# A change to a kernel

A Trainium2 kernel in raw Bass. Each change is traced through the code before it is run; then its result is given, and at the end why.

## The inputs

From the reference program:

~~~python
D_MODEL = 2048
BATCH = 1
SEQ = 256
DEPTH = 2
HEAD_DIM = 128
MIX_WIDTH = 2048
Q_BLOCK = 128
ROPE_THETA = 10000.0
EPS = 1e-6
MASKED = -1e30
FORCED = 1e9
NSA_HEADS = 8
NSA_KV_GROUPS = 2
NSA_CMP_LEN = 32
NSA_CMP_STRIDE = 16
NSA_CMP_HIDDEN = 256
NSA_SEL_LEN = 64
NSA_SEL_TOPN = 16
NSA_WINDOW = 512
DIFF_HEADS = 4
DIFF_QK_DIM = 64
DIFF_V_DIM = 128
DSA_HEADS = 12
DSA_KV_HEADS = 4
IDX_HEADS = 16
IDX_DIM = 64
DSA_TOPK_MAX = 256
MEM_HEADS = 4
MEM_LEN = 256
EVEN_SPLITS = (
    NSA_HEADS * HEAD_DIM,
    6 * NSA_KV_GROUPS * HEAD_DIM,
    NSA_HEADS * 3,
    NSA_HEADS * HEAD_DIM,
    DIFF_HEADS * 2 * DIFF_QK_DIM,
    DIFF_HEADS * 2 * DIFF_QK_DIM,
    DIFF_HEADS * DIFF_V_DIM,
    DIFF_HEADS * DIFF_V_DIM,
    MEM_HEADS * HEAD_DIM,
    MEM_HEADS * HEAD_DIM,
)
EVEN_IN = sum(EVEN_SPLITS)
ODD_IN = sum(ODD_SPLITS)
DEPTH_2 = 1
POOL_WIDTH = 1024
POOL_WINDOWS = (2, 4, 8, 16)
POOL_GROUPS = len(POOL_WINDOWS)
POOL_GROUP = POOL_WIDTH // POOL_GROUPS
def setup_inputs(seed=0):
    out = dict(first_inputs(seed))
    for name, value in second_inputs(seed + 1).items():
        if name != "x":
            out[name + "_2"] = value
    return out
def setup_inputs(seed=0):
    import zlib
    import numpy as np
    out = dict(_drawn_inputs(seed))
    spreads = {}
    factors = {'norm_gain': 3.049,
     'mem_norm_gain': 8.0,
     'mem_qk_gain': 8.0,
     'nsa_qk_gain': 8.0,
     'diff_qk_gain': 5.539,
     'diff_lambda': 7.103,
     'diff_subln_gain': 6.381,
     'dsa_qk_gain': 8.0,
     'g_mix_2': 4.806,
     'g_cross_2': 8.0,
     'g_mem_2': 8.0,
     'g_ffn_2': 64.0,
     'g_final_2': 7.839}
    for name, (base, spread) in spreads.items():
        noise = np.random.default_rng([zlib.crc32(name.encode()), seed]).standard_normal(out[name].shape)
        drawn = base * np.exp(spread * noise) if base else spread * noise
        out[name] = __import__('jax').numpy.asarray(drawn.astype(out[name].dtype))
    for name, factor in factors.items():
        out[name] = (out[name] * factor).astype(out[name].dtype)
    return out
~~~

## The kernel

This version passes the check below. Parts that the changes do not touch are left out, as marked.

~~~python
import math
from contextlib import ExitStack
import concourse.bass as bass
from concourse import mybir
import numpy as np
F32 = mybir.dt.float32
F32R = mybir.dt.float32r
BF16 = mybir.dt.bfloat16
I32 = mybir.dt.int32
U32 = mybir.dt.uint32
ALU = mybir.AluOpType
ACT = mybir.ActivationFunctionType
AX = mybir.AxisListType.X
P = 128
D = 2048
S = 256
NT = S // P
# ... lines 18 to 22 left out
RAW = 4
RAW_AT = 4096 + 4 * (NT * D + KC * 2 * S)
# ... lines 25 to 33 left out
def tables():
    f = np.float32
    out = {}
    out["ident"] = np.eye(P, dtype=f)
# ... lines 38 to 51 left out
    inv2 = (f(500000.0) ** (-np.arange(0, 32, 2, dtype=f) / f(32))).astype(f)
    out["inv2"] = np.tile(inv2[None], (P, 1))
# ... lines 54 to 84 left out
def build_in(nc, A, out, ctx):
    def sb(name, shape, dt=F32):
        return ctx.enter_context(nc.sbuf_tensor(name, shape, dt))
    def sem(name):
        return ctx.enter_context(nc.semaphore(name))
    ps = ctx.enter_context(nc.psum_tensor("ps", [P, 8, 512], F32))
    sb("to_2048", [P, 480])
    x = sb("x", [P, NT, D])
    hT = sb("hT", [P, KC, 2, S], F32R)
    hT_hi, hT_lo = hT[:, :, 0], hT[:, :, 1]
    w_lo = sb("w_lo", [P, RAW, 2048], F32R)
    w_hi = sb("w_hi", [P, RAW, 2048], F32R)
    raw = nc.alloc_sbuf_tensor_at("raw", [P, RAW, 2048], F32, offset=RAW_AT)
# ... lines 98 to 102 left out
    ident = sb("ident", [P, P])
# ... lines 104 to 107 left out
    small = sb("small", [P, 256])
# ... lines 109 to 117 left out
    landed = [sem(f"landed{s}") for s in range(RAW)]
    hi_done = sem("hi_done")
    lo_done = sem("lo_done")
# ... lines 121 to 152 left out
    mem_in = sem("mem_in")
    mem_half = sem("mem_half")
# ... lines 155 to 171 left out
    row_in = [sem(f"row_in{b}") for b in range(3)]
    row_used = sem("row_used")
    x_away = sem("x_away")
    x_back = sem("x_back")
# ... lines 176 to 181 stand in the diff
    fin_r = sem("fin_r")
    x_in = sem("x_in")
    fin_in = sem("fin_in")
    fin_sum = sem("fin_sum")
# ... lines 186 to 216 left out
    class Gemm:
        def __init__(self, w, c0, c1, dst, step=COLS, order=(0, 1, 2, 3)):
# ... lines 219 to 223 left out
            self.adds = dst is None
# ... lines 225 to 231 left out
    class OutGemm:
        def __init__(self, w, parts, columns):
# ... lines 234 to 237 left out
            for j, c, _, _ in self.steps[0] + self.steps[1]:
# ... lines 239 to 243 left out
    Y = W(0, NT, D)
    M_PROJ = Y[:, :, 0:1024]
# ... lines 246 to 253 left out
    RAWT, WINDOWS = W(10240, 4, S), Y[:, :, 0:1024]
# ... lines 255 to 264 left out
    g_memkv = [None, None]
    g_m = [None, None]
    g_out = [None, None]
    g_memkv[0] = Gemm(part("mem_w_kv", 0), 0, 1024, ("split2", MKV, MV[0]))
    g_memkv[1] = Gemm(part("mem_w_kv", 1), 0, 1024, ("split2", MKV1, MV1))
# ... lines 270 to 322 left out
    class Turn:
        def __init__(self, blocks, split=False, dve_only=False):
            self.first, self.blocks, self.split = len(turn_counts) - 1, blocks, split
# ... lines 326 to 347 left out
        return Turn(blocks, split=True)
# ... lines 349 to 396 left out
    for t in range(NT):
        for h in range(4):
            bu.append(dict(tile=t, nk=t + 1, kind="diff", q=[BQT[:, 2 * h + i, t * P:(t + 1) * P] for i in range(2)],
                           k=[BKT[:, h], BKT[:, h]],
                           v=[(lambda c_, h=h: B_PROJ[:, c_, 1024 + h * DH:1024 + (h + 1) * DH])],
                           mask=causal, dst=Y[:, t, 1024 + h * DH:1024 + (h + 1) * DH], gate=None))
# ... lines 403 to 417 left out
    plan["y0a"] = row_turn(Y, None, (2, 3))
# ... lines 419 to 422 left out
    def nsa_units(kv, comp):
        return plain_units(8, lambda h: AQT[:, h], lambda h: AKT[:, 2 * kv + h // 4],
                           lambda h: (lambda c_: A_PROJ[:, c_, EA_KV + 768 + 512 * kv + (h // 4) * DH:
                                                        EA_KV + 768 + 512 * kv + (h // 4 + 1) * DH]),
                           lambda t, h: Y[:, t, h * DH:(h + 2) * DH], mask=causal, causal_keys=True, kind="gated",
# ... lines 428 to 432 left out
    plan["y0b"] = row_turn(Y, None, (0, 1))
# ... lines 434 to 440 left out
    plan["y1a"] = row_turn(Y, None, (3,))
# ... lines 442 to 446 left out
    plan["ac"] = Attention(plain_units(
        12, lambda h: CQT[:, h], lambda h: CKT[h // 3],
        lambda h: (lambda c_: C_PROJ[:, c_, 2048 + (h // 3) * DH:2048 + (h // 3 + 1) * DH]),
        lambda t, h: Y[:, t, h * DH:(h + 2) * DH], mask=mask2, causal_keys=True, kind="silued",
        gate=lambda t, h: [C_PROJ[:, t, 3664 + (h + i) * DH:3664 + (h + i + 1) * DH] for i in range(2)]))
    plan["y1b"] = row_turn(Y, None, (0, 1, 2))
# ... lines 453 to 456 left out
    plan["ad"] = Attention(plain_units(
        8, lambda h: DQT[:, h], lambda h: DKT[:, h],
        lambda h: (lambda c_: D_PROJ[:, c_, 3072 + h * DH:3072 + (h + 1) * DH]),
        lambda t, h: Y[:, t, h * DH:(h + 2) * DH], mask=mask2, causal_keys=True, kind="dilated"), aside=True)
    plan["y2"] = row_turn(Y, None, (2, 3), shift=8)
    plan["mem2"] = row_turn(Y, G_MEM2)
# ... lines 463 to 465 left out
    plan["ax"] = Attention(plain_units(
        4, lambda h: XQT[:, h], lambda h: XKT[:, h],
        lambda h: (lambda c_: XKV[:, c_, 512 + h * DH:512 + (h + 1) * DH]),
        lambda t, h: Y[:, t, h * DH:(h + 2) * DH]))
    plan["y3"] = row_turn(Y, None, (0,))
    plan["x4"] = row_turn(Y, G_FFN)
# ... lines 472 to 494 left out
    ROWS = [W(22912, D), W(18432, D), x[:, 1]]
    HROW, GROW = W(20864, D), W(22912, D)
    x_kept = nc.dram_tensor("x_kept", (P, D), F32, kind="Internal").ap()
# ... lines 498 to 533 left out
    LAM = W(11264, 4, 64)
    GFIN = W(16384, D)
    XG, XG1 = W(4096, 1024), W(8192, D)
    posi = sb("posi", [P, NT], I32)
    inv2 = sb("inv2", [P, 16])
# ... lines 539 to 553 stand in the diff
            sp.dma_start(dst, it.src).then_inc(landed[n % RAW], 16)
            if n == RAW - 1:
                for t in range(NT):
                    sp.dma_start(x[:, t], A["x"][0, t * P:(t + 1) * P]).then_inc(x_in, 16)
        uu = A["w_u_t"]
        vv = A["w_v_2"][0].rearrange("(r c) d -> c r d", c=E1)
        for n, (what, q) in enumerate(order):
            of = uu if what == "U" else vv
            for m in range(QTR):
                e = QTR * n + m
                sp.wait_ge(item_used, n_static + e - 4 if e >= 4 else n_static + e - 3)
                sp.dma_start(raw_e[:, e % 5], of[q * QTR + m]).then_inc(landed_e[e % 5], 16)
        for t in range(NT):
            sp.wait_ge(dve_out, t + 1)
            sp.dma_start(out[0, t * P:(t + 1) * P, 1024:2048], x[:, t, 1024:2048]).then_inc(out_done, 16)
# ... lines 569 to 579 left out
    class Steps:
# ... lines 581 to 589 left out
        def meet(self):
            self.arrive()
            self.wait_all()
        def arrive(self):
            self.phase += 1
            self.eng.drain().then_inc(over, 1)
        def wait_all(self):
            self.eng.wait_ge(over, 3 * self.phase)
        def begin(self, g):
            self.slot, self.base = -1, g if isinstance(g, int) else 4 * g.first
# ... lines 600 to 602 left out
        def meet_at(self, slot):
            self.arrive()
# ... lines 605 to 620 left out
        def side(self, program, n):
            if program is not None:
                self.slot = n - self.base
                next(program, None)
        def rest(self, program):
            self.slot = 10 ** 6
            for _ in program:
                pass
    @block.tensor
    def _(pe):
        st = Steps(pe, None)
        turns = {}
        def turn_pair(name):
            if name not in turns:
                turns[name] = [turn_steps(plan[name]), 0]
            steps, pair = turns[name]
            if name == "mem0":
                pe.wait_ge(mem_half, 32)
                if pair >= 2:
                    pe.wait_ge(mem_in, 32)
            if name == "x0":
                pe.wait_ge(x_in, 32)
            if name == "mem2":
                pe.wait_ge(mem_in, 64)
            if name == "y0a" and pair == 0:
                pe.wait_ge(o_used, plan["ab"].first + len(plan["ab"].units))
            if name == "y0a" and pair == 0:
                st.take()
            if name == "y0b":
                pe.wait_ge(gated, 2 + pair)
            if name == "y1b":
                pe.wait_ge(o_used, plan["ac"].first + 6 + 2 * pair + 2)
            if name in ("x1", "x2"):
                pe.wait_ge(evac_dve, g_out[name == "x2"].dve0 + 4 + pair + 1)
            if name == "x3":
                pe.wait_ge(evac_dve, g_out2.dve0 + 8)
            if name == "y2" and pair == 0:
                attended(plan["ad"])
            next(steps)
            turns[name][1] += 1
        def gemm(g, side=None, turned=None, turning=None):
            n_full = sum(w == g.step for w in g.widths)
            def group(i, q, width, turned=None, turning=None, order=(0, 1, 2, 3)):
                par = (g.first + q) % 2
# ... lines 665 to 673 stand in the diff
                            hi, lo = hT_hi[:, c, t * P:(t + 1) * P], hT_lo[:, c, t * P:(t + 1) * P]
                            wh = w_hi[:, j, k * width:(k + 1) * width]
                            wl = w_lo[:, j, k * width:(k + 1) * width]
                            pe.matmul(o, hi, wh, start=(j + k == 0), stop=False)
# ... lines 678 to 684 stand in the diff
                    if side is not None:
                        st.side(side, 4 * (g.first + i) + j)
            def emptied(i):
                if not isinstance(i, int) or g.dve0 + i - 1 > 0:
                    if not g.adds:
                        pe.wait_ge(evac_act, i + (g.act0 - 1))
                    pe.wait_ge(evac_dve, i + (g.dve0 - 1))
            pairs = n_full // 2 if n_full >= 4 and side is None and not turned and not turning else 0
# ... lines 693 to 707 left out
        def out_part(g, p, rows=None, ahead=0, turning=None, side=None, after=None):
            first, sum0, steps = g.part(p)
            for _ in range(ahead):
                turn_pair(rows)
# ... lines 712 to 714 left out
            for m, (j, c, begins, ends) in enumerate(steps):
# ... lines 716 to 721 left out
                if g is g_out2 and p == 0:
                    pe.wait_ge(mix_lo, 4 * j + 4)
                pe.wait_ge(lo_done, n + 1)
                for k in range(4):
                    for t in range(NT):
                        o = ps[:, 2 * ((g.first + n_sum) % 2) + t, :]
                        hi, lo = hT_hi[:, 4 * j + k, t * P:(t + 1) * P], hT_lo[:, 4 * j + k, t * P:(t + 1) * P]
                        wh, wl = w_hi[:, n % RAW, k * COLS:(k + 1) * COLS], w_lo[:, n % RAW, k * COLS:(k + 1) * COLS]
# ... lines 730 to 734 left out
                if ahead and m == 0 and len(g.parts[p]) > ahead:
                    turn_pair(rows)
                if turning and m in turning[1]:
                    turn_pair(turning[0])
                st.side(side, n)
        def turn(T):
            for _ in turn_steps(T):
                pass
        def turn_steps(T):
            for b, (srcs, outs) in enumerate(T.blocks):
# ... lines 745 to 751 left out
                for i, s in enumerate(srcs):
                    rows, w = s.shape[0], s.shape[-1]
                    mm = pe.transpose(ps[0:w, 4 + n % 4, i * P:i * P + rows], s, ident[0:rows, 0:rows])
# ... lines 755 to 757 left out
        def scores(n):
# ... lines 759 to 762 left out
            for i in range(2):
                o = ps[:, u["bank"], i * w:(i + 1) * w]
                if u["mask"] is not None:
# ... lines 766 to 773 left out
        def attend(T):
            for _ in attend_steps(T):
                pass
        def attend_steps(T, started=None):
# ... lines 778 to 784 left out
            for r in range(N + 1):
# ... lines 786 to 788 left out
                if r < N:
# ... lines 790 to 799 left out
                    for i in range(len(u["v"])):
                        for c in range(u["nk"]):
                            mm = pe.transpose(ps[:, pt, m * P:(m + 1) * P],
                                              PB[:, n % 2, i, c * P:(c + 1) * P], ident[:])
# ... lines 804 to 841 left out
        def qk_phases():
            for _ in range(3):
                st.meet()
        def cmp_gemm(side):
            for j in range(2):
                pe.wait_ge(evac_act, cmp_act0 - 1 + j)
                pe.wait_ge(evac_dve, cmp_dve0 - 1 + j)
                for q in range(4):
                    n = 4 * cmp_first + 4 * j + q
                    pe.wait_ge(lo_done, n + 1)
                    pe.wait_ge(blk_lo, 4 * j + q + 1)
                    for l in range(8):
                        o = ps[0:32, 2 * ((cmp_first + j) % 2), 0:CMP_HID]
                        hi, lo = c_hi[:, q % 2, l * 32:l * 32 + 32], c_lo[:, q % 2, l * 32:l * 32 + 32]
                        wh = w_hi[:, n % RAW, l * CMP_HID:(l + 1) * CMP_HID]
                        wl = w_lo[:, n % RAW, l * CMP_HID:(l + 1) * CMP_HID]
# ... lines 858 to 863 left out
        def first_side():
# ... lines 865 to 869 left out
            yield from turn_steps(plan["raw"])
# ... lines 871 to 905 left out
        def compressed(r):
            if r == 5:
                pe.wait_ge(comp_soft, 2)
                for t in range(NT):
                    mm = pe.transpose(ps[:, 1, t * P:(t + 1) * P], PC[:, t], ident[:])
# ... lines 911 to 961 left out
        def index_side():
# ... lines 963 to 970 left out
            for v in range(16):
                t, b = v // 8, v % 8
                if v >= 2:
                    pe.wait_ge(relu_done, v - 1)
                for i in range(2):
                    mm = pe.matmul(ps[:, 4 + v % 2, i * S:(i + 1) * S], IQT[:, b, t * P:(t + 1) * P], IKZ[:, i],
                                   start=(i == 0), stop=True, skip_group_check=True)
# ... lines 978 to 986 stand in the diff
        st.begin(g_m[0])
        gemm(g_m[0], side, turned="x0")
        st.rest(side)
        side = first_side()
# ... lines 991 to 999 left out
        for r, _ in enumerate(attend_steps(plan["as"], compressed_scores)):
# ... lines 1001 to 1019 left out
        gemm(g_in2, side, turned="x2")
# ... lines 1021 to 1023 left out
        gemm(g_xk, turned="mem2")
# ... lines 1025 to 1027 left out
        gemm(g_xq, side, turned="x3")
        st.rest(side)
        st.meet()
        turn(plan["xq"])
        st.meet()
        attend(plan["ax"])
        st.meet()
        turn(plan["y3"])
        st.meet()
        for j in range(4):
            n = 4 * co_first + j
            pe.wait_ge(lo_done, n + 1)
            for t in range(NT):
# ... lines 1041 to 1043 left out
                for k in range(4):
                    hi, lo = hT_hi[:, k, t * P:(t + 1) * P], hT_lo[:, k, t * P:(t + 1) * P]
                    wh, wl = w_hi[:, n % RAW, k * 512:(k + 1) * 512], w_lo[:, n % RAW, k * 512:(k + 1) * 512]
# ... lines 1047 to 1050 left out
        def scaled_pair(q):
            pe.wait_ge(rows_act, q + 1)
            pe.wait_ge(rows_dve, q + 1)
            turn_pair("x4")
# ... lines 1055 to 1071 left out
        for g in range(4):
# ... lines 1073 to 1075 left out
            for j in range(4):
                n = 4 * (pq_first + g) + j
                pe.wait_ge(lo_done, n + 1)
                if g == 0:
                    pe.wait_ge(turn_dve, turn_counts[plan["x4"].first + 2 * j + 2][1])
                for k in range(4):
                    for c in range(4):
# ... lines 1083 to 1087 left out
                        pe.matmul(o, w_hi[:, n % RAW, a:a + P], hT_hi[:, kc], start=first, stop=False,
                                  skip_group_check=True)
                        pe.matmul(o, w_hi[:, n % RAW, a:a + P], hT_lo[:, kc], start=False, stop=False,
                                  skip_group_check=True)
                        mm = pe.matmul(o, w_lo[:, n % RAW, a:a + P], hT_hi[:, kc], start=False, stop=last,
# ... lines 1093 to 1101 left out
        st.meet()
        def activations(i, s, q):
            e = u_first[q] - n_static + 4 * i + s
            pe.wait_ge(lo_done, 4 * i + (u_first[q] + s + 1))
# ... lines 1106 to 1127 left out
        def outputs(i, s, q, first, last):
            e = v_first[q] - n_static + 4 * i + s
            pe.wait_ge(lo_done, 4 * i + (v_first[q] + s + 1))
# ... lines 1131 to 1192 left out
    def sm(a, n=1):
        return small[:, a:a + n]
# ... lines 1195 to 1204 left out
    J_sub = head_jobs(Y, 1024, 4, DH, 2, 0.8, False)
# ... lines 1206 to 1215 left out
    def _(act):
        st = Steps(act, act_step)
# ... lines 1218 to 1220 left out
        def load(dst, src):
            act.dma_start(dst, src).then_inc(late_in, 16)
            late[0] += 16
        def loaded():
            act.wait_ge(late_in, late[0])
        def split(q, s, size):
            e = 4 * q + s - n_static if isinstance(q, int) else -1
            if e >= 0:
                act.wait_ge(item_used, n_static + e - 2)
                act.wait_ge(landed_e[e % 5], 16 * (e // 5) + 16)
                act.activation(hi_e[:, e % 3], raw_e[:, e % 5], ACT.Copy).then_inc(hi_done, 1)
                return
            act.wait_ge(landed[s], 16 * q + 16)
            act.activation(w_hi[:, s, 0:size], raw[:, s, 0:size], ACT.Copy).then_inc(hi_done, 1)
        deferred = []
        def settle():
            if deferred:
                n = deferred.pop() + 2
                split(n // 4, n % 4, items[n].size if n < n_static else 2048)
        def ahead(n, last=False):
# ... lines 1241 to 1245 left out
            split(n // 4, n % 4, items[n].size if n < n_static else 2048)
        turns = {}
        def turn_pair(name):
            if name not in turns:
                turns[name] = turn_steps(plan[name])
            next(turns[name])
        def gemm(g, side=None, turned=None, turning=None, rows=None):
            def evac(i):
# ... lines 1254 to 1256 left out
                par, w = (g.first + i) % 2, g.widths[i]
                dst = g.dst[1 + i][:, 0, 0:w] if isinstance(g.dst, tuple) else g.dst[:, 0, i * g.step:i * g.step + w]
                act.wait_ge(norm_r, norms[0])
                act.activation(dst, ps[:, 2 * par, 0:w], ACT.Copy, scale=sm(NR)).then_inc(evac_act, 1)
# ... lines 1261 to 1267 stand in the diff
                    if j == 1 and i > 0:
                        evac(i - 1)
                    if i == len(g.widths) - 1 and j == 3:
                        evac(i)
                    if turning and i == len(g.widths) - 1 and j in turning[1]:
                        turn_pair(turning[0])
                    st.side(side, 4 * (g.first + i) + j)
        def out_part(g, p, rows=None, fore=0, turning=None, side=None):
            first, sum0, steps = g.part(p)
            for _ in range(fore):
                turn_pair(rows)
            if rows == "y2":
                for t in range(NT):
                    act.dma_start(Y[:, t], A["mem_2"][t * P:(t + 1) * P]).then_inc(mem_in, 16)
            for m in range(len(steps)):
                ahead(first + m, m == len(steps) - 1)
                if fore and m == 0 and len(g.parts[p]) > fore:
                    turn_pair(rows)
                if turning and m in turning[1]:
                    turn_pair(turning[0])
                st.side(side, first + m)
        def norm_part(rows, slot, short):
            for t in range(NT):
                if slot == (0 if short else 1 + t):
                    act.activation(Y[:, t], rows[:, t], ACT.Square, accum_out=sm(NSUM + t)).then_inc(norm_sum, 1)
# ... lines 1293 to 1296 left out
        def turn(T):
            for _ in turn_steps(T):
                pass
        def turn_steps(T):
            for b, (srcs, outs) in enumerate(T.blocks):
                n = T.first + b
                if T.split:
                    act.wait_ge(turn_ready, n + 1)
                    for hi, lo, (c0, c1), gain in outs:
                        act.activation(hi, ps[:, 4 + n % 4, c0:c1], ACT.Copy,
                                       scale=1.0 if gain is None else gain).then_inc(turn_act, 1)
                elif n % 2 == 0:
                    act.wait_ge(turn_ready, n + 1)
                    for dst, (r0, r1), (c0, c1), scale in outs:
# ... lines 1311 to 1313 left out
                        act.activation(dst, src, ACT.Copy, scale=scale or 1.0).then_inc(turn_act, 1)
                if b % 2 == 1:
                    yield
        def attend(T):
            for _ in attend_steps(T):
                pass
        def attend_steps(T):
            N = len(T.units)
            lag = 2 if T.aside and T.rework else 1
            for r in range(N + lag):
# ... lines 1324 to 1334 left out
                if r >= lag:
# ... lines 1336 to 1342 left out
                    act.activation(PTB[:, n % 2, 0:m], ps[:, pt, 0:m * P].rearrange("p (m q) -> p m q", m=m),
                                   ACT.Copy).then_inc(pt_ready, 1)
                yield
        def squares(jobs, sq=SQ):
            for j, (src, n, dh, *_, where) in enumerate(jobs):
# ... lines 1348 to 1357 left out
        def qk(jobs, tables=(), mid=None, end=None):
            for _ in squares(jobs):
                pass
            loaded()
            st.meet()
            for dst, src in tables:
                load(dst, src)
# ... lines 1365 to 1368 left out
            loaded()
            st.meet()
            if end:
                end()
            st.meet()
        def silu(ap):
            act.activation(ap, ap, ACT.Silu)
        def gain_rows(pairs):
            for slot, ap in pairs:
                load(gsm[:, slot, 0:ap.shape[-1]], ap.partition_broadcast(P))
        def keys_side():
# ... lines 1380 to 1385 stand in the diff
            act.activation(sm(SS, tot), sm(SS, tot), ACT.Sqrt)
            yield from st.pair_at(AT_MK_HEADS)
            yield from st.pair_at(AT_MK_TURN)
            yield from st.until(AT_MK_TURN + 1)
            yield from turn_steps(plan["mk0"])
# ... lines 1391 to 1394 left out
        def odd_loads():
            act.wait_ge(gated, 3)
            load(MK[1], mk_kept)
            yield
            load(MV[1], mv_kept)
            yield
            gain_rows([(3, A["mem_qk_gain"][1, 0])])
            yield
            gain_rows([(0, A["dsa_qk_gain"][0, 0])])
            yield
            gain_rows([(1, A["dsa_qk_gain"][0, 1])])
            yield
            load(ROPE64_IN, A["rope64"])
        def memory_side(l):
            loaded()
# ... lines 1410 to 1415 left out
            if l == 0:
                for kept, src in ((mk_kept, MK1), (mv_kept, MV1)):
                    act.dma_start(kept, src).then_inc(kv_out, 16)
                gain_rows([(0, A["diff_qk_gain"][0, 0]), (1, A["diff_qk_gain"][0, 1]), (2, A["nsa_qk_gain"][0, 2])])
                load(LAM.rearrange("p a b -> p (a b)"),
                     A["diff_lambda"][0].rearrange("a b -> (a b)").partition_broadcast(P))
                load(ROPE64, A["rope64"])
                load(ROPE_A, A["rope128"])
                load(PET, A["pe_t"])
                load(W2, A["cmp_w2"])
                load(ROPE_C, A["rope_cmp"])
                load(VIS, A["cmp_vis"])
            yield from st.pair_at(AT_MEM_HEADS)
            silu(M_PROJ[:, :, 512:1024])
            loaded()
            yield from st.pair_at(AT_MEM_TURN)
            if l == 0:
                gain_rows([(3, A["nsa_qk_gain"][0, 3])])
# ... lines 1434 to 1437 left out
        def block(m):
            if m >= 2:
                act.wait_ge(item_used, 4 * cmp_first + m - 1)
            act.activation(c_hi[:, m % 2], WINDOWS[:, m // 4, m % 4 * S:(m % 4 + 1) * S], ACT.Copy).then_inc(blk_hi, 1)
        def first_side():
# ... lines 1443 to 1445 left out
            yield from turn_steps(plan["raw"])
            loaded()
# ... lines 1448 to 1465 left out
            gain_rows([(2, A["diff_subln_gain"][0])])
# ... lines 1467 to 1470 left out
            gain_rows([(j, A["nsa_qk_gain"][0, j]) for j in range(2)])
# ... lines 1472 to 1495 left out
            loaded()
# ... lines 1497 to 1504 left out
            loaded()
# ... lines 1506 to 1537 left out
        def compressed(r):
# ... lines 1539 to 1541 left out
            if r == 6:
                act.wait_ge(comp_mm, 2)
                act.activation(PCT, ps[:, 1, 0:2 * P].rearrange("p (t k) -> p t k", t=NT), ACT.Copy
                               ).then_inc(comp_turned, 1)
        def pool_loads():
            load(WPOOL.rearrange("p (g c) e -> p g c e", g=4),
                 A["w_pool_2"][0].rearrange("g (c p) e -> p g c e", p=P))
            yield
            load(POOLM, A["pool"].rearrange("p s g t -> p (s g) t"))
            yield
            load(sm(176, 8), A["pool_scale_2"])
# ... lines 1553 to 1556 left out
            load(inv2[:], A["inv2"])
        def pool_side():
            yield from st.until(AT_ANGLES - 1)
            loaded()
# ... lines 1561 to 1566 left out
            for b in range(2):
                act.activation(MIXT[:, 2 * b:2 * b + 2], ps[:, 4 + b, :].rearrange("p (a t) -> p a t", a=2), ACT.Copy)
            load(COUNT, A["dil_count"])
            load(W(16896, NT, S), A["dil_mask"])
            yield from st.until(AT_DQ - 1)
            loaded()
# ... lines 1573 to 1580 left out
            for c in range(8):
                act.wait_ge(mix_ready, c // 2 + 1)
                act.activation(hT_hi[:, c], ps[:, 4 + c // 2, (c % 2) * S:(c % 2 + 1) * S], ACT.Copy,
# ... lines 1584 to 1586 left out
        def index_side():
            yield from memory_side(1)
            yield from st.until(AT_ROPE - 1)
            loaded()
# ... lines 1591 to 1612 left out
            load(ROPE_IN, A["rope128"])
# ... lines 1614 to 1616 left out
            loaded()
# ... lines 1618 to 1620 left out
            act.activation(sm(SS, tot), sm(SS, tot), ACT.Sqrt)
            yield from st.pair_at(AT_HEADS)
            yield from st.until(AT_C_SILU)
            act.wait_ge(evac_act, g_cz.act0 + 3)
            act.wait_ge(evac_dve, g_cz.dve0 + 3)
# ... lines 1626 to 1643 stand in the diff
        side = keys_side()
        st.begin(g_m[0])
        gemm(g_m[0], side, turned="x0", rows=x)
        st.rest(side)
        side = first_side()
# ... lines 1649 to 1666 left out
        for r, _ in enumerate(attend_steps(plan["as"])):
# ... lines 1668 to 1684 left out
        gemm(g_in2, side, turned="x2", rows=x)
# ... lines 1686 to 1688 left out
        gemm(g_xk, turned="mem2", rows=Y)
# ... lines 1690 to 1692 left out
        gemm(g_xq, side, turned="x3", rows=x)
        st.rest(side)
        st.meet()
        turn(plan["xq"])
        st.meet()
        attend(plan["ax"])
        st.meet()
        turn(plan["y3"])
        st.meet()
        load(IOTA, A["iota"])
        load(GROW, A["ffn_row"].partition_broadcast(P))
        for j in range(2):
            load(SKN[:, j], A["sub_keys"][j])
        def squared(j):
            act.wait_ge(evac_dve, co_dve0 + j + 1)
            for t in range(NT):
                act.activation(Y[:, t, j * 512:(j + 1) * 512], x[:, t, j * 512:(j + 1) * 512], ACT.Square,
# ... lines 1710 to 1716 left out
        loaded()
# ... lines 1718 to 1721 left out
        def scale_rows(q):
            act.activation(Y[:, 0, q * 512:(q + 1) * 512], x[:, 0, q * 512:(q + 1) * 512], ACT.Copy, scale=sm(NR)
                           ).then_inc(rows_act, 1)
        for q in range(4):
            scale_rows(q)
            if q in (1, 2):
                turn_pair("x4")
        settle()
        turn_pair("x4")
        def pq_evac(g):
            act.wait_ge(item_used, 4 * (pq_first + g) + 4)
            act.activation(PQT[:, 4 * g:4 * g + 2], ps[:, 2 * (g % 2), :].rearrange("p (a t) -> p a t", a=2),
                           ACT.Copy).then_inc(evac_act, 1)
        def take_scores(g):
            act.wait_ge(key_ready, 2 * g + 1)
            act.activation(SC[:, 0, 4 * g:4 * g + 4], ps[:, 4 + 2 * g % 4, :].rearrange("p (a t) -> p a t", a=4),
                           ACT.Copy).then_inc(key_act, 1)
        for g in range(4):
            for j in range(4):
                ahead(4 * (pq_first + g) + j, g == 3 and j == 3)
                if g + j == 0:
                    turn_pair("x4")
# ... lines 1744 to 1752 left out
        st.meet()
# ... lines 1754 to 1757 left out
        def u_split(i, s, q):
            split(i + (u_first[q] // 4 + (s + 2) // 4), (s + 2) % 4, 2048)
        def keep(i, s):
            act.wait_ge(gate_used, 4 * i + (s + 3))
            act.wait_ge(gates_out[s % 2], 32 * i + 16 * (s // 2 + 1))
            act.activation(STAGE[:, s % 2].rearrange("p (e t) -> p e t", t=TG),
                           ps[:, 2 + 2 * (s % 2):4 + 2 * (s % 2), :].rearrange("p a (t e) -> p e (a t)", t=TG // 2)[:, QTR:E1],
                           ACT.Copy).then_inc(kept, 1)
# ... lines 1766 to 1773 left out
        def high(i, s, q):
            if not isinstance(i, int) or 4 * i + s >= 4 or q > LASTU:
                act.wait_ge(item_used, 4 * i + (v_first[q] + s - 3))
            if q > LASTU and isinstance(i, int) and i + s == 0:
                act.wait_ge(weighed, PIECES + 2 * QTR)
            if q == 0 and isinstance(i, int) and i + s == 0:
                act.wait_ge(gate_used, 2 + STEPS)
            act.activation(C[s][:, 0:SD], CTS[q % 2][:, bass.ds(4 * i + s, 1)].rearrange("p a t -> p (a t)"),
                           ACT.Copy).then_inc(c_hi_done, 1)
        def u_part(q):
# ... lines 1784 to 1796 left out
            for s in range(RAW):
                if q == 0 and s == RAW - 2:
# ... lines 1799 to 1801 left out
                    act.activation(IOTA_B, IOTA.unsqueeze(2).broadcast_to([P, P, 2]), ACT.Copy).then_inc(paired, 1)
# ... lines 1803 to 1813 left out
        for pair, keys in ((E1B, E1T), (E2B, E2T)):
            act.activation(pair, keys[:, 0:SD].rearrange("p (u j) -> p u j", j=2), ACT.Copy).then_inc(paired, 1)
# ... lines 1816 to 1821 left out
        for q in range(PARTS):
            def v_step(i, s, last=False):
# ... lines 1824 to 1827 left out
                if not (last and s >= 2 and q == PARTS - 1):
                    split(i + (v_first[q] // 4 + (s + 2) // 4), (s + 2) % 4, 2048)
# ... lines 1830 to 1864 left out
        def left(t, src):
            act.wait_ge(fin_r, t + 1)
            act.activation(x[:, t, 0:1024], src, ACT.Copy, scale=sm(136 + t)).then_inc(act_out, 1)
# ... lines 1868 to 1889 left out
    def _(pool):
# ... lines 1891 to 1922 left out
    def _(dve):
        st = Steps(dve, dve_step)
# ... lines 1925 to 1928 left out
        def split(q, s, size):
            dve.wait_ge(hi_done, 4 * q + (s + 1))
            e = 4 * q + s - n_static if isinstance(q, int) else -1
            if e >= 0:
                dve.tensor_tensor(lo_e[:, e % 5], raw_e[:, e % 5], hi_e[:, e % 3].bitcast(F32),
                                  ALU.subtract).then_inc(lo_done, 1)
                return
            dve.tensor_tensor(w_lo[:, s, 0:size], raw[:, s, 0:size], w_hi[:, s, 0:size].bitcast(F32),
                              ALU.subtract).then_inc(lo_done, 1)
        deferred = []
        def settle():
            if deferred:
                n = deferred.pop() + 2
                split(n // 4, n % 4, items[n].size if n < n_static else 2048)
        def ahead(n, last=False):
# ... lines 1944 to 1948 left out
            split(n // 4, n % 4, items[n].size if n < n_static else 2048)
        turns = {}
        def turn_pair(name):
            if name not in turns:
                turns[name] = turn_steps(plan[name])
            next(turns[name])
        def gemm(g, side=None, turned=None, turning=None, normed=False):
            def evac(i):
# ... lines 1957 to 1961 left out
                        e = dve.tensor_tensor(xs, xs, ps[:, 2 * par + t, 0:w], ALU.add)
                else:
                    dst = g.dst[1 + i][:, 1, 0:w] if isinstance(g.dst, tuple) else g.dst[:, 1, i * g.step:i * g.step + w]
                    e = dve.tensor_scalar(dst, ps[:, 2 * par + 1, 0:w], sm(NR + 1), None, ALU.mult)
                e.then_inc(evac_dve, 1)
# ... lines 1967 to 1973 stand in the diff
                    if j == 1 and i > 0:
                        evac(i - 1)
                    if i == len(g.widths) - 1 and j == 3:
                        evac(i)
                    if turning and i == len(g.widths) - 1 and j in turning[1]:
                        turn_pair(turning[0])
                    st.side(side, 4 * (g.first + i) + j)
        def out_part(g, p, rows=None, fore=0, turning=None, side=None):
# ... lines 1982 to 1989 left out
            for _ in range(fore):
                turn_pair(rows)
            for m in range(len(steps)):
# ... lines 1993 to 1998 left out
                if fore and m == 0 and len(g.parts[p]) > fore:
                    turn_pair(rows)
                if turning and m in turning[1]:
                    turn_pair(turning[0])
                st.side(side, first + m)
        def norm_part(slot, short):
            if slot == (1 if short else 3):
                norms[0] += 1
                dve.wait_ge(norm_sum, 2 * norms[0])
                dve.tensor_scalar(sm(NSUM, 2), sm(NSUM, 2), 1.0 / D, EPS, ALU.mult, ALU.add).then_inc(norm_var, 1)
# ... lines 2009 to 2012 left out
        def turn(T):
            for _ in turn_steps(T):
                pass
        def turn_steps(T):
            for b, (srcs, outs) in enumerate(T.blocks):
                n = T.first + b
                if T.split:
                    for m, (hi, lo, (c0, c1), gain) in enumerate(outs):
                        dve.wait_ge(turn_act, turn_counts[n + 1][0])
                        src = ps[:, 4 + n % 4, c0:c1]
                        if gain is None:
                            dve.tensor_tensor(lo, src, hi.bitcast(F32), ALU.subtract).then_inc(turn_dve, 1)
                        else:
                            dve.scalar_tensor_tensor(out=lo, in0=src, scalar=gain, in1=hi.bitcast(F32),
                                                     op0=ALU.mult, op1=ALU.subtract).then_inc(turn_dve, 1)
# ... lines 2028 to 2039 left out
        def attend(T):
            for _ in attend_steps(T):
# ... lines 2042 to 2101 left out
        def rotate(*args):
            for _ in rotate_steps(*args):
                pass
        def rotate_steps(src, dst, n, dh, C, Sn, r=None, rows=P, ta=TA, tb=TB_):
            half = dh // 2
            if r is not None:
# ... lines 2108 to 2112 left out
            nc_ = hv(W(ta, n * dh)[0:rows], n) if r is None else dst
# ... lines 2114 to 2230 left out
        def block(m):
            dve.wait_ge(blk_hi, m + 1)
            dve.tensor_tensor(c_lo[:, m % 2], WINDOWS[:, m // 4, m % 4 * S:(m % 4 + 1) * S], c_hi[:, m % 2].bitcast(F32),
                              ALU.subtract).then_inc(blk_lo, 1)
# ... lines 2235 to 2238 left out
            yield from turn_steps(plan["raw"])
# ... lines 2240 to 2310 left out
        def compressed(r):
# ... lines 2312 to 2332 left out
            if r in (9, 10, 12, 13):
# ... lines 2334 to 2336 left out
                for h in range(4 * g, 4 * g + 4):
                    y = Y[:, t, h * P:(h + 1) * P]
# ... lines 2339 to 2345 left out
            if r in (15, 17, 18):
                t, cols = ((0, (0, 1024)), None, (1, (0, 512)), (1, (512, 1024)))[r - 15]
                dve.wait_ge(o_used, plan["as"].first + r - 2)
                y = Y[:, t, cols[0]:cols[1]]
                dve.tensor_tensor(y, y, A_PROJ[:, t, EA_Z + cols[0]:EA_Z + cols[1]], ALU.mult).then_inc(gated, 1)
        def rotate_part(c0):
            for t in range(NT):
# ... lines 2353 to 2361 left out
                dve.tensor_tensor(x1, r[0], r[1], ALU.subtract)
                done(dve.tensor_tensor(x2, r[2], r[3], ALU.add))
        def pool_side():
# ... lines 2365 to 2369 left out
            for t in range(NT):
                e = dve.tensor_scalar(ang[:, t], inv2[:], sm(184 + t), None, ALU.mult)
# ... lines 2372 to 2410 left out
            for c in range(8):
                dve.wait_ge(mix_hi, c - c % 2 + 2)
                dve.scalar_tensor_tensor(out=hT_lo[:, c], in0=ps[:, 4 + c // 2, (c % 2) * S:(c % 2 + 1) * S],
                                         scalar=sm(176 + c), in1=hT_hi[:, c].bitcast(F32), op0=ALU.mult,
                                         op1=ALU.subtract).then_inc(mix_lo, 1)
# ... lines 2416 to 2475 left out
                done(dve.tensor_scalar(a[t], a[t], TAKEN / 2, MASKED, ALU.is_gt, ALU.mult))
                done(dve.tensor_tensor(mask2[:, t], a[t], causal[:, t], ALU.min))
            yield from heads
            st.hand()
# ... lines 2480 to 2487 stand in the diff
        dve.wait_ge(const_in, 32)
        dve.tensor_copy(causal[:], W(SCR, NT, S))
        done(dve.tensor_copy(identb[:], W(SCR + 1024, P)))
        gemm(g_memkv[1], turning=("x0", (0, 1, 2)))
# ... lines 2492 to 2508 left out
        for r, _ in enumerate(attend_steps(plan["as"])):
# ... lines 2510 to 2525 left out
        gemm(g_in2, side, turned="x2", normed=True)
# ... lines 2527 to 2529 left out
        gemm(g_xk, turned="mem2", normed=True)
# ... lines 2531 to 2533 left out
        gemm(g_xq, side, turned="x3", normed=True)
        st.rest(side)
        st.meet()
        turn(plan["xq"])
        st.meet()
        attend(plan["ax"])
        st.meet()
        turn(plan["y3"])
        st.meet()
# ... lines 2543 to 2552 left out
        dve.tensor_scalar(sm(NSUM, 2), sm(NSUM, 2), 1.0 / D, EPS, ALU.mult, ALU.add).then_inc(norm_var, 1)
# ... lines 2554 to 2556 left out
        def scale_rows(q):
            dve.tensor_scalar(Y[:, 1, q * 512:(q + 1) * 512], x[:, 1, q * 512:(q + 1) * 512], sm(NR + 1), None, ALU.mult
                              ).then_inc(rows_dve, 1)
        for q in range(4):
            scale_rows(q)
            if q in (1, 2):
                turn_pair("x4")
        settle()
        turn_pair("x4")
# ... lines 2566 to 2586 left out
        def choose():
# ... lines 2588 to 2611 left out
            done(dve.tensor_scalar(by_8, by_8, 1.0, 1.0, ALU.max, ALU.subtract))
            done(dve.scalar_tensor_tensor(out=by_8, in0=by_4, scalar=6.0, in1=by_8, op0=ALU.subtract, op1=ALU.max))
            done(dve.scalar_tensor_tensor(out=by_8, in0=place, scalar=48.0, in1=by_8, op0=ALU.subtract, op1=ALU.max))
# ... lines 2615 to 2621 left out
            dve.tensor_tensor(RANKB[:, 1].rearrange("p t h k -> p (t h k)"), place, by_4, ALU.subtract)
# ... lines 2623 to 2690 left out
        for _ in choosing:
# ... lines 2692 to 2833 left out
        def variance(t):
            dve.wait_ge(fin_sum, 4 * t + 4)
            done(dve.tensor_reduce(sm(136 + t), sm(128 + 4 * t, 4), AX, ALU.add))
            dve.tensor_scalar(sm(136 + t), sm(136 + t), 1.0 / D, EPS, ALU.mult, ALU.add).then_inc(fin_var, 1)
# ... lines 2838 to 2913 left out
~~~

## The check

Each version is built for the chip and then run in the instruction-level simulator with its race detector on. The run must end, and the outputs must be finite and agree with the reference within bounds. A version can fail by a data race, a semaphore race, a deadlock, NaN or inf, wrong values, a read of memory that it has not written, or a refusal by the build. The simulator fills memory that was never written with NaN and refuses most reads of bytes that still belong to an earlier tile. The race detector takes semaphore waits and drains, with what follows from them, as order. Queue order serves between TensorE's matmuls and transposes, except in the row-tile case below; on another engine it does not order a compute instruction's write after an earlier compute instruction's read, whatever the distance. It also counts as data races, when nothing orders them, two engines on one PSUM bank and 32-partition quadrant, reads included; two matmuls from different row tiles of one tiling mode into one bank and quadrant; and two Pool instructions in which different Q7 cores both read or both write the same 16 partitions, the cores being counted from each operand's start partition. A wait on an engine's compute instruction covers its earlier compute instructions. Most reads of SBUF or PSUM bytes last written under another tensor's name are refused, padding included.

## Change 1, to the kernel above

~~~diff
--- before.py
+++ after.py
@@ -176,6 +176,9 @@
     row_gelu = sem("row_gelu")
     row_c = sem("row_c")
     joined = sem("joined")
+    half_hi = sem("half_hi")
+    half_lo = sem("half_lo")
+    ident_in = sem("ident_in")
     gated = sem("gated")
     fin_g = sem("fin_g")
     fin_mul = sem("fin_mul")
@@ -539,15 +542,13 @@
     block = ctx.enter_context(nc.Block())
     @block.sync
     def _(sp):
-        for c, landing in ((0, mem_half), (D // 2, mem_in)):
-            for t in range(NT):
-                sp.dma_start(Y[:, t, c:c + D // 2], A["mem"][t * P:(t + 1) * P, c:c + D // 2]).then_inc(landing, 16)
+        for t in range(NT):
+            sp.dma_start(Y[:, t, 0:D // 2], A["mem"][t * P:(t + 1) * P, 0:D // 2]).then_inc(mem_half, 16)
         for n in range(n_static):
             it = items[n]
-            if n == 0:
-                sp.wait_ge(mem_half, 32)
-            if n == 2:
-                sp.wait_ge(mem_in, 32)
+            if n == 1:
+                for t in range(NT):
+                    sp.dma_start(Y[:, t, D // 2:D], A["mem"][t * P:(t + 1) * P, D // 2:D]).then_inc(mem_in, 16)
             if n >= RAW:
                 sp.wait_ge(item_used, n - RAW + 1)
             dst = raw[:, n % RAW, 0:it.size]
@@ -665,9 +666,15 @@
                 for j in range(4):
                     if turned:
                         pe.wait_ge(turn_dve, turn_counts[plan[turned].first + 2 * j + 2][1])
-                    pe.wait_ge(lo_done, 4 * i + (4 * g.first + j + 1))
+                    opening = g is g_memkv[0] and isinstance(i, int) and i + j == 0
+                    if opening:
+                        pe.wait_ge(half_lo, 1)
+                    else:
+                        pe.wait_ge(lo_done, 4 * i + (4 * g.first + j + 1))
                     n = 4 * g.first + j
                     for k in range(4):
+                        if opening and k == 2:
+                            pe.wait_ge(lo_done, 1)
                         c = 4 * order[j] + k
                         for t in range(NT):
                             o = ps[:, 2 * par + t, 0:width]
@@ -678,7 +685,7 @@
                             pe.matmul(o, hi, wl, start=False, stop=False)
                             mm = pe.matmul(o, lo, wh, start=False, stop=(j == 3 and k == 3))
                     mm.then_inc(item_used, 1)
-                    if turned and j == 0:
+                    if turned and (j == 0 or turned == "mem0" and j == 1):
                         turn_pair(turned)
                     if turning and j in turning[1]:
                         turn_pair(turning[0])
@@ -978,9 +985,11 @@
                 mm.then_inc(rel_ready, 1)
                 if v % 2 == 1:
                     yield
-        st.meet()
-        for _ in range(3):
-            turn_pair("mem0")
+        st.arrive()
+        pe.wait_ge(ident_in, 16)
+        turn_pair("mem0")
+        turn_pair("mem0")
+        st.wait_all()
         gemm(g_memkv[0], turned="mem0")
         gemm(g_memkv[1], turning=("x0", (0, 1, 2)))
         side = keys_side()
@@ -1261,7 +1270,7 @@
             for i in range(len(g.widths)):
                 for j in range(4):
                     ahead(4 * (g.first + i) + j, i == len(g.widths) - 1 and j == 3)
-                    if turned and i + j == 0:
+                    if turned and (i + j == 0 or turned == "mem0" and i == 0 and j == 1):
                         turn_pair(turned)
                     if rows is not None:
                         norm_part(rows, 4 * i + j, len(g.widths) == 1)
@@ -1380,6 +1389,7 @@
             act.wait_ge(evac_act, g_memkv[1].act0 + 2)
             act.wait_ge(evac_dve, g_memkv[1].dve0 + 2)
             yield from squares(J_mk)
+            loaded()
             yield from st.until(AT_MK_ROOTS - 1)
             yield from st.pair_at(AT_MK_ROOTS)
             tot = sum(j[1] for j in J_mk)
@@ -1626,18 +1636,20 @@
             for t in range(NT):
                 silu(C_PROJ[:, t, 3664:5200])
                 yield
-        load(ident[:], A["ident"])
+        act.dma_start(ident[:], A["ident"]).then_inc(ident_in, 16)
         load(gains[:], A["gains"])
-        gain_rows([(3, A["mem_qk_gain"][0, 0]), (1, A["mem_qk_gain"][0, 1]), (2, A["mem_qk_gain"][1, 1])])
+        act.wait_ge(ident_in, 16)
+        act.activation(inv2[:, 0:1], ident[:, 0:1], ACT.Copy)
         loaded()
         st.meet()
+        turn_pair("mem0")
+        act.wait_ge(landed[0], 16)
+        act.activation(w_hi[:, 0, 0:1024], raw[:, 0, 0:1024], ACT.Copy).then_inc(half_hi, 1)
+        act.activation(w_hi[:, 0, 1024:2048], raw[:, 0, 1024:2048], ACT.Copy).then_inc(hi_done, 1)
+        turn_pair("mem0")
         act.dma_start(W(SCR, NT, S), A["causal"]).then_inc(const_in, 16)
         act.dma_start(W(SCR + 1024, P), A["ident"]).then_inc(const_in, 16)
-        act.activation(sm(144), sm(145), ACT.Copy)
-        turn_pair("mem0")
-        turn_pair("mem0")
-        split(0, 0, 2048)
-        turn_pair("mem0")
+        gain_rows([(3, A["mem_qk_gain"][0, 0]), (1, A["mem_qk_gain"][0, 1]), (2, A["mem_qk_gain"][1, 1])])
         deferred.append(-1)
         gemm(g_memkv[0], turned="mem0", rows=Y)
         gemm(g_memkv[1], turning=("x0", (0, 1, 2)))
@@ -1967,7 +1979,7 @@
             for i in range(len(g.widths)):
                 for j in range(4):
                     ahead(4 * (g.first + i) + j, i == len(g.widths) - 1 and j == 3)
-                    if turned and i + j == 0:
+                    if turned and (i + j == 0 or turned == "mem0" and i == 0 and j == 1):
                         turn_pair(turned)
                     if normed:
                         norm_part(4 * i + j, len(g.widths) == 1)
@@ -2480,8 +2492,12 @@
         dve.memset(small[:], 0.0)
         st.meet()
         turn_pair("mem0")
-        turn_pair("mem0")
-        split(0, 0, 2048)
+        dve.wait_ge(half_hi, 1)
+        dve.tensor_tensor(w_lo[:, 0, 0:1024], raw[:, 0, 0:1024], w_hi[:, 0, 0:1024].bitcast(F32), ALU.subtract
+                          ).then_inc(half_lo, 1)
+        dve.wait_ge(hi_done, 1)
+        dve.tensor_tensor(w_lo[:, 0, 1024:2048], raw[:, 0, 1024:2048], w_hi[:, 0, 1024:2048].bitcast(F32), ALU.subtract
+                          ).then_inc(lo_done, 1)
         turn_pair("mem0")
         deferred.append(-1)
         gemm(g_memkv[0], turned="mem0", normed=True)
~~~

### Trace

1. Hunks in order.
 - Semaphores `half_hi`, `half_lo`, `ident_in` are added.
 - SP: the second halves of `Y` (`mem_in`) are issued just before item 1, and two SP waits go.
 - PE `gemm`: the opening item waits on `half_lo`, then on `lo_done` at `k == 2`.
 - PE, ACT and DVE `gemm`: "mem0" also turns at j = 1.
 - PE prelude: `arrive`, a wait on `ident_in`, two pairs, `wait_all`.
 - `keys_side` on ACT gains `loaded()`.
 - ACT prelude: `ident` moves to its own semaphore, a Copy into `inv2[:, 0:1]` is added, item 0 is split in halves, and the three `gsm` loads move after the meet.
 - DVE prelude: item 0 is split in halves and one pair fewer is turned.

2. Pair counts. The SP halves are 1024 columns, or 8 chunks of 128. The `gemm` wait `turn_counts[plan[turned].first + 2 * j + 2][1]` makes step j need blocks 2j and 2j+1, so there are four pairs.
 - PE: two in the prelude, one after j = 0, one after j = 1. Total 4.
 - ACT: one before the split, one after it, then i+j = 0 and j = 1. Total 4.
 - DVE: the same, total 4.
 - The PE condition has no `i` test. The old `j == 0` had none either, and a second group with `turned` set would have run the four-pair generator past its end, so `turned` reaches only the first group. The counts agree.

3. Memory halves. Pairs 0 and 1 read columns 0 to 1023 after `pe.wait_ge(mem_half, 32)`. Pairs 2 and 3 read 1024 to 2047 after `if pair >= 2: pe.wait_ge(mem_in, 32)`. SP adds 2 × 16 to `mem_in`; the later ACT loads for "y2" bring it to 64, which "mem2" waits for. The removed SP waits guarded only loads into other memory (`raw` and `x`), and slots 0 to 3 were fresh. Closed.

4. Does the squaring destroy `Y` before its last transpose? `norm_part` writes `Y[:, t]` in place at slot 1 + t, so first at slot 1, while pair 3 is now turned at slot 1 too. In the ACT loop `turn_pair(turned)` stands before `norm_part(rows, 4 * i + j, ...)`, and `turn_steps` runs `act.wait_ge(turn_ready, n + 1)` for blocks 6 and 7. Every transpose is then complete, and the PE's `mem_in` wait comes along. The order holds by one statement.

5. PE prelude. `st.arrive()` drains and adds 1 to `over`; the transposes run before `over` reaches 3. They read `ident` and `Y` and write banks 4 to 7 for blocks 0 to 3, if `mem0` is the first plan (its construction is left out). `ident` is covered by `pe.wait_ge(ident_in, 16)`, met by one DMA only. ACT and DVE touch PSUM only in `turn_pair` after their meets, behind `turn_ready` and `turn_act`. The PE does not add to `over` again before `wait_all`, so no increment of a later phase can meet the first wait. Closed.

6. ACT prelude. `late[0]` is 16 when `loaded()` runs, so `gains` has landed; the meet that follows passes this to DVE before its first pair. The Copy reads `ident` after `act.wait_ge(ident_in, 16)` and writes `inv2`, which is otherwise written by the later `load(inv2[:], A["inv2"])`. Issue order alone would not order that DMA after the Copy, but the drain in `st.meet()` does. The removed `sm(144)` write leaves the zero from `dve.memset(small[:], 0.0)`. Closed.

7. The half split of item 0. ACT waits `landed[0]` for 16, writes `w_hi[:, 0, 0:1024]` (`half_hi` = 1), then 1024:2048 (`hi_done` = 1). DVE waits `half_hi`, writes the low half (`half_lo` = 1), waits `hi_done` ≥ 1, writes the rest (`lo_done` = 1). Both old counters still rise once for item 0, so the later `hi_done` wait of 4q+s+1 stays right.

8. Does `raw` lie over `w_lo`, so that the first half spoils the second? `RAW_AT` is 4096 + 4 × (4096 + 8192) = 53248. `x` takes 16384 bytes and `hT` 32768, together 49152. With `x` at byte 4096, `raw` coincides with `w_lo`; the bytes ahead of `to_2048` are not printed. A start of `x` at 2048 would put `raw[3]`'s last 2 KiB on `w_hi[0, 0:512]`, and the load of item 4 over item 1's live low part. The passing version would fail by that, so the exact alias is the reading. Elements 0 to 1023 of both names share bytes, and 1024 to 2047 stay under `raw` until the second DVE instruction. ACT's read of the second half is disjoint from DVE's first write, and the second write waits for `hi_done`. The PE reads `w_lo` bytes last written as `w_lo`. Closed.

9. The PE's opening item. `wh` and `wl` take columns `k * width`; the groups of 1024 columns divided in two give width 512, so k = 0, 1 use 0 to 1023, covered by `half_lo` (DVE's own `half_hi` wait covers `w_hi`). k = 2, 3 use 1024 to 2047, and `pe.wait_ge(lo_done, 1)` comes at k = 2, ahead of both t. For i = 1, i + j is not 0 and the old wait runs. The refill of slot 0 (item 4) waits for `item_used` ≥ 1, added by the item's last matmul.

10. Is there a cycle in the first trips? ACT: pair 0, item 0, pair 1, then `ahead(0)`. `settle` with -1 gives item 1; the rest of `ahead` is partly left out, but its last line splits item n + something into a fresh slot early on. The PE's j = 0 needs pair 0 and item 0, both already issued by ACT and DVE before `gemm`. Then the PE transposes pair 2 into banks 4 and 5, freed by pair 0. ACT's slot 0 turn waits for that, and DVE's follows. j = 1 needs pair 1 and item 1, which ACT splits in `ahead(0)` before waiting on pair 2. Pair 3 follows into banks 6 and 7; j = 2 needs pair 2 and item 2, and j = 3 needs pair 3. Items 2 and 3 use untouched slots, and item 4 needs only item 0. The chain is acyclic. The `gemm` banks are 0 and 1 for the first group, away from 4 to 7.

11. The moved `gsm` loads raise `late[0]` to 64 by trace order. The new `loaded()` stands after `squares(J_mk)` and before `st.pair_at(AT_MK_ROOTS)`, after which ACT takes the roots and pairs again at `AT_MK_HEADS`. The gains multiply heads whose roots must exist first, the same shape as `qk`, where `loaded()` precedes a meet. DVE's `keys_side` is left out, so its exact read is not visible. The printed "x0" turns are planned from their own gains, and slots 3, 1, 2 are next overwritten in `memory_side`, much later. `const_in` still counts 32, and DVE waits for it after the first `gemm`. No failure follows from the printed lines.

12. Weighing. No fault is established. The riskiest accesses are the `Y` squaring at slot 1, closed by `turn_pair(turned)` with `act.wait_ge(turn_ready, n + 1)` before `norm_part`, and the late `gsm` loads, closed by the new `loaded()` before the pairing at `AT_MK_ROOTS`. The remaining doubt is in DVE's unprinted `keys_side` and the unprinted part of `ahead`. The forecast is a pass.

Verdict before the run: it passes the check (chance of passing: 82 in 100).

### Result

The version passed the check. It also gave the right result on a Trainium2 chip.

## Why change 1 passed

A near version failed with a data race:

~~~text
RaceCondition: Single-core race (core 0)
READ(small) without proper synchronization with prior op WRITE(small) which is DVE instruction #1, but this READ is only synchronized with DVE instructions through #0.
Prior Instruction I-21147 : DVE Memset out=[dt.float32@small_set:[[256, 128], [1, 256]]] mode=Const constant=0 
Current Instruction I-17458 : ACT Activation out=[dt.float32@small_set+250:[[256, 128], [1, 1]]] in=[dt.float32@small_set+251:[[256, 128], [1, 1]], 0, 1, 0] func=ActivationFunctionType.Copy 
~~~

From that version to this one:

~~~diff
--- before.py
+++ after.py
@@ -179,4 +179,5 @@
     half_hi = sem("half_hi")
     half_lo = sem("half_lo")
+    ident_in = sem("ident_in")
     gated = sem("gated")
     fin_g = sem("fin_g")
@@ -985,7 +986,9 @@
                 if v % 2 == 1:
                     yield
-        st.meet()
+        st.arrive()
+        pe.wait_ge(ident_in, 16)
         turn_pair("mem0")
         turn_pair("mem0")
+        st.wait_all()
         gemm(g_memkv[0], turned="mem0")
         gemm(g_memkv[1], turning=("x0", (0, 1, 2)))
@@ -1634,7 +1637,8 @@
                 silu(C_PROJ[:, t, 3664:5200])
                 yield
-        load(ident[:], A["ident"])
+        act.dma_start(ident[:], A["ident"]).then_inc(ident_in, 16)
         load(gains[:], A["gains"])
-        act.activation(sm(250), sm(251), ACT.Copy)
+        act.wait_ge(ident_in, 16)
+        act.activation(inv2[:, 0:1], ident[:, 0:1], ACT.Copy)
         loaded()
         st.meet()
~~~

The easiest place to break is the ScalarE Copy that now stands ahead of the first meet. At that point nothing orders ScalarE after VectorE's `dve.memset(small[:], 0.0)`, so any operand in `small` is exposed. The near version had `act.activation(sm(250), sm(251), ACT.Copy)` there. The message names that pair: the Activation reads `small_set+251` while the Memset of all 256 columns, DVE instruction #1, is unordered with it; ScalarE was synchronized with VectorE only through #0.

This version takes both operands out of `small`: `act.activation(inv2[:, 0:1], ident[:, 0:1], ACT.Copy)`. Its input is written by one DMA, and `act.wait_ge(ident_in, 16)` stands directly before the Copy. Its output column is rewritten later by `load(inv2[:], A["inv2"])`, behind the drain in `st.meet()`. The old kernel's `act.activation(sm(144), sm(145), ACT.Copy)` also read `small`, but after `st.meet()`, which ordered it behind the Memset.

The same semaphore lets TensorE turn two pairs before the meet completes: `pe.wait_ge(ident_in, 16)` covers `ident`, `mem_half` covers `Y`. The deciding rule, that a read needs a wait that puts it behind another engine's write, comes from the check and the message.

The trace in hindsight. The forecast was right. Step 6 decided it: it covers the Copy's input by `ident_in` and its output by the drain in the meet. It did not remark that keeping both operands out of `small` is what avoids the Memset, the risk that the near version's run shows.

Recounted: 53248 for `raw`, 49152 for `x` with `hT`, four pairs on each engine, and 64 in `late[0]` all agree.

Step 8 rested on unprinted bytes ahead of `to_2048`, step 10 on the unprinted part of `ahead`, step 11 on VectorE's unprinted `keys_side`. The pass settles these for the simulator, and the given chip run gave the right result. Step 12 ranked the `Y` squaring and the `gsm` loads as riskiest, above the Copy.

To carry over. When an instruction is moved or added ahead of an engine's first meet, check each operand against what the other engines write before that meet, initial memsets included, and find the wait that covers it.
